# A change to a kernel

A Trainium2 kernel in raw Bass. Each change is traced through the code before it is run; then its result is given, and at the end why.

## The inputs

From the reference program:

~~~python
D_MODEL = 2048
BATCH = 1
SEQ = 256
DEPTH = 1
MIX_WIDTH = D_MODEL
DIFF_WIDTH = MIX_WIDTH // 2
MLA_WIDTH = MIX_WIDTH - DIFF_WIDTH
DH_DIFF = 64
DV_DIFF = 2 * DH_DIFF
H_DIFF = DIFF_WIDTH // DV_DIFF
QK_NOPE = 128
QK_ROPE = 64
QK_HEAD = QK_NOPE + QK_ROPE
V_MLA = 128
H_MLA = MLA_WIDTH // V_MLA
Q_LORA = 512
KV_LORA = 256
ROPE_THETA = 10000.0
D_FF = ((8 * D_MODEL + 3 * 256 - 1) // (3 * 256)) * 256
REL_BUCKETS = 32
REL_MAX_DIST = 128
Q_BLOCK = 128
EPS = 1e-6
Q_DIFF_COLS = H_DIFF * 2 * DH_DIFF
K_DIFF_COLS = H_DIFF * 2 * DH_DIFF
V_DIFF_COLS = H_DIFF * DV_DIFF
IN_COLS = Q_DIFF_COLS + K_DIFF_COLS + V_DIFF_COLS + Q_LORA + KV_LORA + QK_ROPE
MIX_WIDTH_2 = D_MODEL
GROUP_WIDTH = MIX_WIDTH_2 // 4
HEAD_DIM = 128
N_HEADS_PER_MIXER = GROUP_WIDTH // HEAD_DIM
CHUNK = 128
SHORT_CONV = 3
CONFORMER_CONV = 31
POOL_WINDOWS = (2, 4, 8, 16)
POOL_GROUP = GROUP_WIDTH // len(POOL_WINDOWS)
D_FF_2 = ((8 * D_MODEL // 3 + 255) // 256) * 256
PLE_DIM = 256
def setup_inputs(seed=0):
    out = dict(first_inputs(seed))
    for name, value in second_inputs(seed + 1).items():
        if name != "x":
            out[name + "_2"] = value
    return out
def setup_inputs(seed=0):
    import zlib
    import numpy as np
    out = dict(_drawn_inputs(seed))
    spreads = {}
    factors = {'g_norm1': 8.0,
     'g_q_diff': 8.0,
     'g_k_diff': 8.0,
     'lambda_vecs': 8.0,
     'g_subln': 24.021,
     'g_q_a': 8.0,
     'g_kv_a': 8.0,
     'g_q_mla': 8.0,
     'g_k_mla': 8.0,
     'g_norm2': 7.48,
     'sgu_ln_g_2': 49.6,
     'sgu_ln_b_2': 200.0,
     'sgu_b_2': 37.192,
     'cf_conv_b_2': 86.373,
     'cf_ln_g_2': 200.0,
     'cf_ln_b_2': 200.0,
     'norm_ple_g_2': 200.0,
     'norm_mix_g_2': 5.242,
     'pool_w_2': 3.689,
     'pool_scale_2': 8.0,
     'norm_ffn_g_2': 8.0,
     'p_2': 8.0,
     'w_ple_gate_2': 8.0,
     'w_ple_proj_2': 8.0}
    for name, (base, spread) in spreads.items():
        noise = np.random.default_rng([zlib.crc32(name.encode()), seed]).standard_normal(out[name].shape)
        drawn = base * np.exp(spread * noise) if base else spread * noise
        out[name] = __import__('jax').numpy.asarray(drawn.astype(out[name].dtype))
    for name, factor in factors.items():
        out[name] = (out[name] * factor).astype(out[name].dtype)
    return out
~~~

## The kernel

This version passes the check below. Parts that the changes do not touch are left out, as marked.

~~~python
import math
from contextlib import ExitStack
import concourse.bass as bass
import numpy as np
from concourse import mybir
F32 = mybir.dt.float32
F32R = mybir.dt.float32r
I32 = mybir.dt.int32
ALU = mybir.AluOpType
ACT = mybir.ActivationFunctionType
AX = mybir.AxisListType
P = 128
# ... lines 13 to 17 left out
PK = 2
UP = KT // PK
DFF = 5632
FFN_STEPS = DFF // NW
RAW, SPLIT = 6, 3
# ... lines 23 to 51 left out
    exact = half // 2
    n = np.abs(rel)
    large = exact + (np.log(np.maximum(n, 1).astype(np.float32) / np.float32(exact))
                     / np.float32(math.log(REL_MAX_DIST / exact)) * np.float32(half - exact)).astype(np.int32)
    bucket = np.where(rel > 0, half, 0) + np.where(n < exact, n, np.minimum(large, half - 1))
    bucket[2 * S - 1] = 0
    return bucket
def rope_tables():
    inv = (1.0 / (np.float32(10000.0) ** (np.arange(0, ROPE, 2, dtype=np.float32) / np.float32(ROPE)))).astype(np.float32)
    ang = np.arange(S, dtype=np.float32)[:, None] * inv[None, :]
    return np.concatenate([np.cos(ang), np.sin(ang)], axis=1).astype(np.float32)
def pool_matrices():
    s, t = np.arange(S)[:, None], np.arange(S)[None, :]
    out = []
    for w in POOL_WINDOWS:
        inside = ((s <= t) & (s > t - w)).astype(np.float64)
        out.append(inside / np.minimum(t + 1, w) - (s == t))
    return np.stack(out, axis=1).astype(np.float32)
def stages():
    sizes = (("in1", 8 * UP), ("q_b", 3 * 2), ("kv_b", 4), ("out1", 4 * UP),
             ("ffn1", FFN_STEPS * (2 * UP + 4 * 2)), ("in2", 8 * UP), ("out2", 4 * UP),
             ("ffn2", FFN_STEPS * (2 * UP + 4 * 2)), ("ple_g", 4 * UP))
    first, n = {}, 0
    for name, size in sizes:
        first[name] = n
        n += size
    return first, n
FIRST, PIECES = stages()
LO_DVE = FIRST["ffn1"] + AHEAD
LO_MIX, LO_POOL, LO_PLE = FIRST["in2"] + 6, FIRST["ffn2"] + UP, FIRST["ple_g"] + 6
LOW_RANGES = ((LO_DVE, True), (LO_MIX, False), (LO_POOL, True), (LO_PLE, False),
              (PIECES, True))
FFN_PIECES = FFN_STEPS * (2 * UP + 4 * 2)
FFN_HI = 6
CONVENTIONAL = [(part, j) for part in (0, 1) for j in range(2, UP)]
STEP_ORDER = [("c", 0), ("b11", 0), ("c", 1), ("sum_u", 0), ("sum_v", 0), ("b22", 0), ("c", 2), ("sum_w", 0), ("b21", 0), ("c", 3),
              ("sum_z", 0)] + [("c", k) for k in range(4, len(CONVENTIONAL))]
STEP_PIECES = [item for item in STEP_ORDER if item[0] not in ("sum_u", "sum_w", "sum_z")]
M_C0, M_B11, M_C1, M_V, M_B22, M_C2, M_B21, M_C3 = range(8)
LOW_FIRST = M_C3 + 1
GATE_END = 1 + STEP_PIECES.index(("c", UP - 3))
TURN_AFTER = ("c", 4)
SUMS = {"sum_u": 0, "sum_w": 1, "sum_z": 2}
def step_source(m):
    kind, k = STEP_PIECES[m]
    return {"c": CONVENTIONAL[k], "b11": (0, 2 * k), "sum_v": (1, 2 * k), "b22": (1, 2 * k + 1), "b21": (0, 2 * k + 1)}[kind]
def ffn_first(p):
    return next((FIRST[name] for name in ("ffn1", "ffn2") if FIRST[name] <= p < FIRST[name] + FFN_PIECES), None)
def hi_free(p):
# ... lines 101 to 115 stand in the diff
IN1_WOVEN = 3
IN1_BANKS = (0, 2, 4, 2, 0, 2, 0, 2)
LAT_TAIL = 832 - NW
def in1_piece(p):
    if p < UP * IN1_WOVEN:
        return p % IN1_WOVEN, p // IN1_WOVEN
    return p // UP, p % UP
def in1_end(r):
    return 1 + max(p for p in range(8 * UP) if in1_piece(p)[0] == r)
def in1_width(p):
    return LAT_TAIL if in1_piece(p)[0] == 1 else NW
IN2_ORDER = (5, 6, 7, 0, 1, 2, 4, 3)
N_SMALL = 3
N_OUT1, N_OUT2 = 23, 35
N_PLE = 19
MIX_ORDER = (3, 0, 1, 2)
LATE, LATE_TILES = 1, 4
MIX_TILES = [4 * g + k for g in MIX_ORDER for k in range(4)]
OUT2_PIECES = [(u, j) for first, end in ((0, 4), (4, 6), (6, 8)) for u in (0, 1) for j in range(first, end)] + \
    [(u, j) for u in (2, 3) for j in range(UP)]
OUT2_ENDS = (14, 16, 24, 32)
LEAD = 4
AUX = {"cols": (2, 9, 10, 11, 12, 13, 14, 15, 19, 20), "cq": 16, "ckv": 18, "mix1": 21, "gate": 29, "p": 33, "gate2": (34, 35, 40, 41), "h2": (36, 37, 38, 39, 42, 43, 44, 45), "in2": 46, "conf": 54, "pool": 57, "pool_w": 59, "su": 65, "ffn2": 71, "ple": 79}
OPERANDS = {"h1": 0, "cq": 8, "ckv": 10, "mix1": 11, "p": 19, "h2": 20, "in2": 28, "ffn2": 36, "ple": 44}
def aux_bank(b):
    if b in AUX["cols"][:EIGHTHS]:
        return 6
    return 4 + b % (3 if b < AUX["mix1"] else 4)
def aux_before(b):
    return next((k for k in range(b - 1, -1, -1) if aux_bank(k) == aux_bank(b)), None)
def build(nc, io):
    with ExitStack() as ctx:
        def sem(name):
            return ctx.enter_context(nc.semaphore(name))
        base = 16512
        def at(name, kb, shape, dt=F32):
            return nc.alloc_sbuf_tensor_at(name, shape, dt, offset=base + int(kb * 1024))
        x = at("x", 0, [P, TT, D])
        y = at("y", 16, [P, TT, D])
        raw = at("raw", 32, [P, RAW, PK, NW])
        w_lo = at("w_lo", 32, [P, RAW, PK, NW], F32R)
        w_hi = at("w_hi", 56, [P, SPLIT, PK, NW], F32R)
        fm_hi = at("fm_hi", 68, [P, KT, S], F32R)
        fm_lo = at("fm_lo", 84, [P, KT, S], F32R)
        fm_t = at("fm_t", 84, [P, KT, S])
        gate = at("gate", 100, [P, D])
        c_wide = at("c_wide", 100, [P, KT, 32])
        half_rows = at("half_rows", 102, [P, 2, NW])
        folded = at("folded", 189, [P, D])
# ... lines 165 to 259 left out
        def hi_tile(p):
            f = ffn_first(p)
            if f is None:
                return w_hi[:, p % SPLIT, :, :]
            k = (p - f) % FFN_HI
            return w_hi[:, (f + k) % SPLIT, :, :] if k < SPLIT else w_hi_more[k - SPLIT][:, :, :]
# ... lines 266 to 270 left out
        raw_landed = [sem(f"raw_landed{i}") for i in range(RAW)]
        hi_ready, lo_ready, pieces_used = sem("hi_ready"), sem("lo_ready"), sem("pieces_used")
        ada_landed = [sem(f"ada_landed{i}") for i in range(ADA)]
        ada_used, rows_ready, c_ready, ada_folded = sem("ada_used"), sem("rows_ready"), sem("c_ready"), sem("ada_folded")
        gated, h1_ready, lo_dve = sem("gated"), sem("h1_ready"), sem("lo_dve")
# ... lines 276 to 309 left out
        form_summed, form_hi, form_lo, form_used = sem("form_summed"), sem("form_hi"), sem("form_lo"), sem("form_used")
# ... lines 311 to 316 left out
        def sp_block2(sp, piece):
            def units(name, view, order):
                for n, u in enumerate(order):
                    for j in range(UP):
                        p = FIRST[name] + n * UP + j
                        if name == "in2" and (n, j) == (0, RAW):
# ... lines 323 to 328 left out
                        piece(p, p % RAW, view, j, u)
            units("in2", io["w_in_2"], IN2_ORDER)
            for n, (u, j) in enumerate(OUT2_PIECES):
                p = FIRST["out2"] + n
                piece(p, p % RAW, io["w_out_2"], MIX_TILES[j * PK] // PK, u)
# ... lines 334 to 338 left out
            sp.wait_ge(pieces_used, FIRST["ffn2"] + FFN_PIECES)
# ... lines 340 to 348 left out
        def sp_ffn(sp, piece, name, g_view, u_view, d_view, between=None):
            f = FIRST[name]
            for m in range(2 * UP):
                if m == RAW and between:
                    between()
                piece(f + m, (f + m) % RAW, (g_view, u_view)[m // UP], m % UP, 0)
            with sp.Fori(0, FFN_STEPS - 1) as i:
                for m in range(24):
                    p = i * 24 + f + 16 + m
                    slot = (f + 16 + m) % RAW
# ... lines 359 to 364 left out
            for d in range(8):
                p = f + 16 + 24 * (FFN_STEPS - 1) + d
                piece(p, p % RAW, d_view, (FFN_STEPS - 1) * 2 + d % 2, d // 2)
# ... lines 368 to 374 left out
        def _(sp):
            def piece(p, slot, view, j, u, width=NW):
                if not isinstance(p, int) or p >= RAW:
                    sp.wait_ge(pieces_used, p - RAW + 1)
                sp.dma_start(raw[:, slot, :, 0:width], weight_tile(view, u, j, width)).then_inc(raw_landed[slot], 16)
            def weights(p):
                if p < FIRST["q_b"]:
                    r, j = in1_piece(p)
                    u, width = IN1_ORDER[r], in1_width(p)
                    piece(p, p % RAW, io["w_in"], j, u, width)
                elif p < FIRST["kv_b"]:
                    u, j = (p - FIRST["q_b"]) // 2, (p - FIRST["q_b"]) % 2
                    piece(p, p % RAW, io["w_q_b"], j, u)
                elif p < FIRST["out1"]:
                    u = p - FIRST["kv_b"]
                    piece(p, p % RAW, io["w_kv_b"], 0, u)
                else:
                    u, j = (p - FIRST["out1"]) // UP, (p - FIRST["out1"]) % UP
                    piece(p, p % RAW, io["w_out"], j, u)
# ... lines 394 to 411 left out
            for p in range(FIRST["out1"] + RAW):
# ... lines 413 to 436 left out
            for m in range(RAW, 4 * UP):
# ... lines 438 to 449 left out
        def act_block2(env, operand_hi, squares_x, operand_while):
# ... lines 451 to 547 left out
            act_ffn(env, "ffn2", FFN_STEPS, operand_while)
# ... lines 549 to 570 left out
            def scaled(t, first, end):
                act.activation(result[:, t, first:end], result[:, t, first:end], ACT.Copy, scale=x_rstd[:, t:t + 1]).then_inc(last_act, 1)
# ... lines 573 to 580 left out
        def act_ffn(env, name, done, operand_while):
            act, split, splits, split_body = env
            f = FIRST[name]
            a, before = f + 2 * UP, FFN_STEPS - 1 if done else 0
# ... lines 585 to 598 left out
            def sum_hi(i, k, summed):
                act.wait_ge(form_summed, i * 4 + 4 * before + summed)
                act.activation(sum_w_hi[k][:, :, :], sum_raw[k][:, :, :], ACT.Copy).then_inc(form_hi, 1)
            def forms(i):
                split_body(i, a, 24, (M_C0, M_B11))
                sum_hi(i, 0, 1)
                split_body(i, a, 24, (M_C1,))
                act.wait_ge(form_summed, i * 4 + 4 * before + 2)
                split_body(i, a, 24, (M_V, M_B22, M_C2))
                act.wait_ge(pieces_used, i * 24 + a + M_B11 + 1)
# ... lines 609 to 611 left out
                split_body(i, a, 24, (M_B21, M_C3))
# ... lines 613 to 622 left out
            with act.Fori(0, FFN_STEPS - 2) as i:
                split_body(i, a, 24, range(LOW_FIRST, 14))
# ... lines 625 to 629 left out
            i = FFN_STEPS - 2
            split_body(i, a, 24, range(LOW_FIRST, 14))
# ... lines 632 to 637 left out
            p = a + 24 * (FFN_STEPS - 1)
# ... lines 639 to 644 left out
        def _(act):
            def split(p, like, rounds, width=NW):
                slot = like % RAW
# ... lines 648 to 650 left out
                act.activation(hi_tile(like)[:, :, 0:width], raw[:, slot, :, 0:width], ACT.Copy).then_inc(hi_ready, 1)
            def splits(a, b, width=NW):
                for p in range(a, min(b, PIECES)):
                    split(p, p, 16 * (p // RAW + 1), width)
            def split_body(i, a, body, which):
                for m in which:
                    p = a + m
                    split(i * body + p, p, i * (16 * (body // RAW)) + 16 * (p // RAW + 1))
            def operand_hi(dst, gain, banks, first_bank, start=0, shift=None):
                for k in range(start, banks):
# ... lines 661 to 663 left out
                    for kt in (2 * k, 2 * k + 1):
                        src, scale = bank[:, kt % 2 * S:(kt % 2 + 1) * S], gain[:, kt:kt + 1]
                        if shift is None:
# ... lines 667 to 670 left out
            def squares_x(before, u):
                act.wait_ge(x_cols, before + u + 1)
# ... lines 673 to 676 left out
            def operand_while(p, unit_pieces, before, bank, gain, late=True, ahead=0):
                if not ahead:
                    splits(p + AHEAD, p + 2 * unit_pieces + AHEAD)
                for u in range(4):
                    squares_x(before, u)
# ... lines 682 to 709 left out
            def part_splits(a, b):
                for p in range(a, b):
                    split(p, p, 16 * (p // RAW + 1), in1_width(p) if p < FIRST["q_b"] else NW)
# ... lines 713 to 833 left out
                        if p < f - 3:
                            embedding_hi(p - 98 - AHEAD)
                    embedding_hi(2)
                    embedding_hi(3)
                cols = slice(u * NW, (u + 1) * NW)
                for t in range(TT):
                    if u == 3 and t == 1:
                        splits(f, f + 1)
                    act.wait_ge(x_ready, u + 1 + (t if u == 3 else 0))
                    last = act.activation(y[:, t, cols], x[:, t, cols], ACT.Square, accum_out=x_sq[:, 4 * t + u:4 * t + u + 1])
                last.then_inc(sumsq_act, 1)
                if u == 1:
                    operand_hi(p_hi, unit_gain, 1, AUX["p"])
            def embedding_unit(u):
                act.wait_ge(emb_summed, u + 1)
                act.wait_ge(unit_read, N_PLE + u)
                for t in range(TT):
                    last = act.activation(emb_first[:, t, u * NW:(u + 1) * NW], ps[:, 2 * ((N_PLE + u) % 2) + t, :], ACT.Copy, scale=0.5)
                last.then_inc(unit_read, 1)
            act.wait_ge(rstd_ready, 2)
            scale_second(0)
            scale_second(1)
            embedding_unit(0)
            embedding_unit(1)
            operand_hi(fm_hi, gain2, 2, AUX["h2"], shift=shift2)
            embedding_unit(2)
            splits(f + 1, f + 2)
            operand_hi(fm_hi, gain2, 4, AUX["h2"], 2, shift2)
            embedding_unit(3)
            splits(f + 2, f + 3)
            scale_second(2)
            scale_second(3)
            splits(f + AHEAD, f + AHEAD + 1)
            operand_hi(fm_hi, gain2, 6, AUX["h2"], 4, shift2)
            splits(f + AHEAD + 1, f + AHEAD + 2)
            operand_hi(fm_hi, gain2, 8, AUX["h2"], 6, shift2)
            splits(f + AHEAD + 2, f + 2 * AHEAD)
            act_ffn(act_ffn_env, "ffn1", 0, operand_while)
            act_block2(act_ffn_env, operand_hi, squares_x, operand_while)
        def pool_block2(pool, rests, rest_loop):
            rests(FIRST["in2"] + AHEAD, LO_MIX)
            pool.wait_ge(block2_landed, 5 * 16)
            pool.affine_select(out=sgu_rows[:, :, :], in_=sgu_rows[:, :, :], compare_op=ALU.is_ge, fill=0.0, base=0,
                               pattern=[[0, 4], [-1, P]], channel_multiplier=1).then_inc(sgu_masked, 1)
            pool.wait_ge(part_hi, 5)
            pool.wait_ge(part_lo, 2)
            pool.tensor_tensor(mix_lo[:, 4:8, :], part[:, 0, :, :], mix_hi[:, 4:8, :], ALU.subtract).then_inc(part_lo, 1)
            pool_ffn(rests, rest_loop, pool, "ffn2", LO_POOL - FIRST["ffn2"], True)
            rests(FIRST["ple_g"] + AHEAD, LO_PLE)
# ... lines 883 to 895 stand in the diff
        def _(pool):
            def mla_operands():
                half, steps = ROPE // 2, [0]
                def stepped(ins):
                    steps[0] += 1
                    ins.then_inc(mla_step, 1)
                    pool.wait_ge(mla_step, steps[0])
                def rope_gains(g):
                    cos, sin = cs[:, :, 0:half], cs[:, :, half:ROPE]
                    g1 = g[:, 0:half].unsqueeze(1).to_broadcast([P, TT, half])
                    g2 = g[:, half:ROPE].unsqueeze(1).to_broadcast([P, TT, half])
                    for k, (a, b) in enumerate(((cos, g1), (sin, g2), (cos, g2), (sin, g1))):
                        last = pool.tensor_tensor(turn[:, k, :, 0:half], a, b, ALU.mult)
                    stepped(last)
                def spread(width, t):
                    return rstd[:, 16 + 8 * t:24 + 8 * t].unsqueeze(2).to_broadcast([P, HEADS, width])
                pool.wait_ge(mla_rstd, 1)
                rope_gains(gk_rope)
                rt = rope_t[:, :, 0:TT * half].rearrange("p a (t c) -> p a t c", t=TT)
                k1, k2 = lat[:, :, 768:768 + half], lat[:, :, 768 + half:832]
                for o, (a, b, op) in enumerate((((k1, 0), (k2, 1), ALU.subtract), ((k2, 2), (k1, 3), ALU.add))):
                    pool.tensor_tensor(rt[:, 0], a[0], turn[:, a[1], :, 0:half], ALU.mult)
                    stepped(pool.tensor_tensor(rt[:, 1], b[0], turn[:, b[1], :, 0:half], ALU.mult))
                    stepped(pool.tensor_tensor(rope_k[:, :, o * half:(o + 1) * half], rt[:, 0], rt[:, 1], op))
                rope_gains(gq_rope)
                for t in range(TT):
                    pool.tensor_tensor(k_pe[:, t, :, :], rope_k[:, t, :].unsqueeze(1).to_broadcast([P, HEADS, ROPE]),
                                       spread(ROPE, t), ALU.mult)
                    pool.tensor_tensor(kv_mla[:, t, :, 0:NOPE], kv_mla[:, t, :, 0:NOPE], spread(NOPE, t), ALU.mult)
                rt = rope_t[:, :, :].rearrange("p a (h c) -> p a h c", h=HEADS)
                for t in range(TT):
                    x1, x2 = q_mla[:, t, :, NOPE:NOPE + half], q_mla[:, t, :, NOPE + half:QK]
                    for o, (a, b, op) in enumerate((((x1, 0), (x2, 1), ALU.subtract), ((x2, 2), (x1, 3), ALU.add))):
                        pool.tensor_tensor(rt[:, 0], a[0], turn[:, a[1], t, 0:half].unsqueeze(1).to_broadcast([P, HEADS, half]), ALU.mult)
                        stepped(pool.tensor_tensor(rt[:, 1], b[0], turn[:, b[1], t, 0:half].unsqueeze(1).to_broadcast([P, HEADS, half]),
                                                   ALU.mult))
                        stepped(pool.tensor_tensor(q_pe[:, t, :, o * half:(o + 1) * half], rt[:, 0], rt[:, 1], op))
                pool.sem_inc(mla_ready, 1)
            def rest(p, like, width=NW):
                slot = like % RAW
                pool.wait_ge(hi_ready, p + 1)
                pool.tensor_tensor(w_lo[:, slot, :, 0:width], raw[:, slot, :, 0:width], hi_tile(like)[:, :, 0:width],
                                   ALU.subtract).then_inc(lo_ready, 1)
            def rests(a, b, width=NW):
                for p in range(a, min(b, PIECES)):
                    rest(p, p, width)
            def rest_loop(i, a, body, which):
                for m in which:
                    rest(i * body + a + m, a + m)
# ... lines 945 to 961 left out
            pool_ffn(rests, rest_loop, pool, "ffn1", LO_DVE - FIRST["ffn1"], False)
            pool_block2(pool, rests, rest_loop)
        def dve_block2(env):
# ... lines 965 to 996 left out
            for k in range(2):
                bank = aux()
                dve.wait_ge(part_hi, k + 1)
                for e in range(2):
                    g = 2 * k + e
                    last = dve.scalar_tensor_tensor(mix_lo[:, 12 + g, :], bank[:, e * S:(e + 1) * S], col_b[:, 48 + g:49 + g],
                                                    mix_hi[:, 12 + g, :], ALU.mult, ALU.subtract)
# ... lines 1004 to 1028 left out
            for t in range(TT):
                for h in range(4):
                    k = 4 * t + h
                    v = z[:, t, 512 + h * P:512 + (h + 1) * P]
                    last = dve.tensor_scalar(v, v, mean_var[:, k, 0:1], rstd[:, k:k + 1], ALU.subtract, ALU.mult)
# ... lines 1034 to 1076 left out
            for k in range(2):
                bank = aux()
                dve.wait_ge(part_hi, 2 + k + 1)
                link(dve.scalar_tensor_tensor(mix_lo[:, 2 * k:2 * k + 2, :].rearrange("p k t -> p (k t)"), bank, 0.5,
                                              mix_hi[:, 2 * k:2 * k + 2, :].rearrange("p k t -> p (k t)"), ALU.mult, ALU.subtract))
# ... lines 1082 to 1118 left out
            dve.scalar_tensor_tensor(mix_lo[:, 8:12, :].rearrange("p k t -> p (k t)"), conf, 0.5,
                                     mix_hi[:, 8:12, :].rearrange("p k t -> p (k t)"), ALU.mult, ALU.subtract).then_inc(part_lo, 1)
# ... lines 1121 to 1138 left out
            dve_ffn(env, "ffn2", FFN_STEPS, col_b[:, 16:32])
# ... lines 1140 to 1175 left out
        def dve_ffn(env, name, done, next_gain):
            dve, link = env["dve"], env["link"]
            f = FIRST[name]
            a, before = f + 2 * UP, FFN_STEPS - 1 if done else 0
            def mix_operands():
                full = sum_raw[0][:, :, :].rearrange("p k n -> p (k n)").rearrange("p (k t) -> p k t", t=S)
                first, second = slice(0, P), slice(P, S)
                link(dve.tensor_tensor(full, fm_hi[:, 0:4, :], fm_lo[:, 0:4, :], ALU.add))
                link(dve.tensor_tensor(mixed_tiles[:, 1, :, :], full[:, 0:2, second], full[:, 2:4, second], ALU.subtract))
                link(dve.tensor_tensor(mixed_tiles[:, 2, :, :], mixed_tiles[:, 1, :, :], full[:, 0:2, first], ALU.subtract))
                dve.tensor_tensor(mixed_tiles[:, 3, :, :], full[:, 0:2, first], full[:, 0:2, second], ALU.subtract)
                link(dve.tensor_tensor(mixed_tiles[:, 0, :, :], mixed_tiles[:, 2, :, :], full[:, 2:4, first], ALU.add))
                dve.sem_inc(mixed_raw, 1)
                dve.wait_ge(mixed_hi_ready, 2 if done else 1)
                dve.tensor_tensor(mixed_lo[:, :, :, :], mixed_tiles[:, :, :, :], mixed_hi[:, :, :, :], ALU.subtract).then_inc(mixed_lo_ready, 1)
            def hidden_of(j, up):
                dve.wait_ge(silu_step, j + 1)
                if done:
                    for t in range(TT):
                        last = dve.scalar_tensor_tensor(hidden[:, t, :], silu_t[:, t, :], x_gate[:, t:t + 1], up[:, t, :], ALU.mult, ALU.mult)
                else:
                    last = dve.scalar_tensor_tensor(hidden[:, :, :], silu_t[:, :, :], 0.5, up, ALU.mult, ALU.mult)
                last.then_inc(hidden_ready, 1)
            def silu_first():
                dve.wait_ge(tanh_done, done + 1)
                dve.scalar_tensor_tensor(silu_t[:, :, :], silu_t[:, :, :], 1.0, ps[:, 0:2, :], ALU.add, ALU.mult).then_inc(silu_step, 1)
                dve.wait_ge(silu_step, done + 1)
                dve.sem_inc(gate_read, 1)
                dve.wait_ge(pieces_used, a)
                if done:
                    dve.wait_ge(hidden_turned, done)
                hidden_of(done, ps[:, 2:4, :])
            def gate_sums(i):
                dve.wait_ge(pieces_used, i * 24 + a + GATE_END)
                for t in range(TT):
                    last = dve.tensor_tensor(sums[:, t, :], ps[:, t, :], sums[:, t, :], ALU.add)
                last.then_inc(gate_read, 1)
                dve.wait_ge(gate_read, i + done + 2)
            def silu(i):
                dve.wait_ge(tanh_done, i + done + 2)
                dve.scalar_tensor_tensor(silu_t[:, :, :], silu_t[:, :, :], 1.0, sums[:, 0:2, :], ALU.add, ALU.mult).then_inc(silu_step, 1)
            def up_sums(i):
                dve.wait_ge(pieces_used, i * 24 + a + 2 * UP)
                for t in range(TT):
                    last = dve.tensor_tensor(sums[:, 2 + t, :], ps[:, 2 + t, :], sums[:, 2 + t, :], ALU.add)
                last.then_inc(up_read, 1)
                dve.wait_ge(up_read, i + before + 1)
                dve.wait_ge(hidden_turned, i + done + 1)
                hidden_of(i + done + 1, sums[:, 2:4, :])
            def drain_forms(i):
                dve.wait_ge(form_used, i * 3 + 3 * before + 3)
                dve.wait_ge(sum_copied, i + before + 1)
                dve.tensor_tensor(sums[:, 1, :], ps[:, 7, :], sums[:, 0, :], ALU.add).then_inc(drain_step, 1)
                dve.wait_ge(drain_step, i * 2 + 2 * before + 1)
                dve.tensor_tensor(sums[:, 2, :], ps[:, 5, :], sums[:, 1, :], ALU.subtract).then_inc(drain_step, 1)
                dve.wait_ge(drain_step, i * 2 + 2 * before + 2)
                dve.tensor_tensor(sums[:, 1, :], sums[:, 1, :], ps[:, 6, :], ALU.add)
                dve.tensor_tensor(sums[:, 3, :], sums[:, 2, :], ps[:, 6, :], ALU.subtract).then_inc(drained, 1)
                dve.wait_ge(drained, i + before + 1)
            def hidden_lo(n, hi=hid_hi, lo=hid_lo, bank=4):
                dve.wait_ge(hid_hi_ready, n)
                dve.tensor_tensor(lo[:, :, :].rearrange("p k t -> p (k t)"), ps[:, bank:bank + 2, :].rearrange("p b t -> p (b t)"),
                                  hi[:, :, :].rearrange("p k t -> p (k t)"), ALU.subtract).then_inc(hid_lo_ready, 1)
# ... lines 1239 to 1248 stand in the diff
            def piece_raw(m):
                return raw[:, (a + m) % RAW, :, :]
            def summed(i, n):
                dve.wait_ge(form_summed, i * 4 + 4 * before + n)
            def forms(i, adds=None):
                if adds:
                    adds(2)
                dve.wait_ge(form_used, i * 3 + 3 * before + 1)
# ... lines 1257 to 1281 stand in the diff
                m = i * 4 + 4 * done + d
                dve.wait_ge(pieces_used, i * 24 + a + 18 + 2 * d)
                dve.wait_ge(down_read, LEAD + m - 3)
                cols, to = slice(d * NW, (d + 1) * NW), x if done else ungated
                for t in range(TT):
                    last = dve.tensor_tensor(to[:, t, cols], ps[:, 4 + 2 * (d % 2) + t, :], to[:, t, cols], ALU.add)
                last.then_inc(down_read, 1)
            def settle(d):
                cols = slice(d * NW, (d + 1) * NW)
                dve.wait_ge(down_read, LEAD + (FFN_STEPS - 2) * 4 + d + 1)
                link(dve.tensor_tensor(ungated[:, :, cols], ungated[:, :, cols], gate2[:, cols].unsqueeze(1).to_broadcast([P, TT, NW]), ALU.mult))
                link(dve.tensor_tensor(x[:, :, cols], x[:, :, cols], ungated[:, :, cols], ALU.add))
            def add_last(d, end):
                m = 4 * (done + FFN_STEPS - 1) + d
                dve.wait_ge(pieces_used, end)
                cols, b = slice(d * NW, (d + 1) * NW), 2 * ((d + 1) % 2)
                if not done:
                    for t in range(TT):
                        last = dve.tensor_tensor(ps[:, b + t, :], ps[:, b + t, :], gate2[:, cols], ALU.mult)
                    last.then_inc(gated, 1)
                    dve.wait_ge(gated, d + 1)
                dve.wait_ge(down_read, LEAD + m - 3)
                for t in range(TT):
                    last = dve.tensor_tensor(x[:, t, cols], ps[:, b + t, :], x[:, t, cols], ALU.add)
                last.then_inc(down_read, 1)
                dve.wait_ge(down_read, LEAD + m + 1)
                dve.sem_inc(x_cols, 1)
            def step_body(i):
                drain_forms(i)
                hidden_lo(i + done + 1)
                gate_sums(i)
                silu(i)
                up_sums(i)
                add_step(i, 0)
                add_step(i, 1)
            mix_operands()
            if not done:
                dve.wait_ge(emb_spilled, 16)
                link(dve.memset(ungated[:, :, :], 0.0))
            silu_first()
            forms(0)
            with dve.Fori(0, FFN_STEPS - 2) as i:
                step_body(i)
                forms(i + 1, lambda d: add_step(i, d))
            i = FFN_STEPS - 2
            step_body(i)
            hidden_lo(i + done + 2, last_hi, last_lo, 0)
            if not done:
                settle(0)
            add_step(i, 2)
# ... lines 1332 to 1337 left out
            p = a + 24 * (FFN_STEPS - 1)
# ... lines 1339 to 1344 left out
        def _(dve):
            counts = {"step": 0, "aux": 0, "stage": OPERANDS["cq"], "low": LO_MIX}
# ... lines 1347 to 1383 left out
            def operand_lo(hi, lo, gain, banks, start=0):
                for k in range(start, banks):
# ... lines 1386 to 1388 left out
                    for kt in (2 * k, 2 * k + 1):
                        last = dve.scalar_tensor_tensor(lo[:, kt, :], bank[:, kt % 2 * S:(kt % 2 + 1) * S], gain[:, kt:kt + 1],
                                                        hi[:, kt, :], ALU.mult, ALU.subtract)
# ... lines 1392 to 1394 left out
            def h2_lo(k):
# ... lines 1396 to 1405 left out
                dve.tensor_tensor(fm_lo[:, 2 * k:2 * k + 2, :].rearrange("p k t -> p (k t)"), stage[:, k % 4, :],
                                  fm_hi[:, 2 * k:2 * k + 2, :].rearrange("p k t -> p (k t)"), ALU.subtract).then_inc(stage_lo, 1)
            def rest(p):
                slot, width = p % RAW, in1_width(p) if p < FIRST["q_b"] else NW
                dve.wait_ge(hi_ready, p + 1)
                dve.tensor_tensor(w_lo[:, slot, :, 0:width], raw[:, slot, :, 0:width], hi_tile(p)[:, :, 0:width],
                                  ALU.subtract).then_inc(lo_dve, 1)
# ... lines 1413 to 1421 left out
            def lows(end):
                for p in range(counts["low"], end):
                    rest(p)
                counts["low"] = max(counts["low"], end)
                if end == LO_POOL:
                    counts["low"] = LO_PLE
# ... lines 1428 to 1440 left out
            def h1_lo(k):
                dve.wait_ge(stage_hi, k + 1)
                dve.tensor_tensor(fm_lo[:, 2 * k:2 * k + 2, :], fm_t[:, 2 * k:2 * k + 2, :], fm_hi[:, 2 * k:2 * k + 2, :],
                                  ALU.subtract).then_inc(stage_lo, 1)
# ... lines 1445 to 1447 left out
            def copy_unit(r, end, dst, width=NW, scale=None, bank=None):
                dve.wait_ge(pieces_used, end)
                for t in range(TT):
                    src = ps[:, (2 * (r % 2) if bank is None else bank) + t, 0:width]
                    if scale is None:
# ... lines 1453 to 1494 left out
            link(dve.tensor_tensor(lam[:, 0:1], lam[:, 1:2], lam[:, 0:1], ALU.subtract))
# ... lines 1496 to 1660 left out
            def embedding_lo(u):
                dve.wait_ge(emb_hi_ready, u + 1)
                dve.tensor_tensor(emb_w_lo[u][:, :, :], emb_raw[u][:, :, :], emb_w_hi[u][:, :, :], ALU.subtract).then_inc(emb_lo_ready, 1)
# ... lines 1664 to 1724 left out
        def pe_block2(env, counts):
            pe, fill, turn_tiles, turn_y, product, unit, unit_by_tiles = (env[k] for k in ("pe", "fill", "turn_tiles", "turn_y", "product", "unit", "unit_by_tiles"))
            f = FIRST["in2"]
            def z_unit(n, part=None):
                if n == 0:
                    pe.wait_ge(down_read, LEAD + 4 * FFN_STEPS - 1)
# ... lines 1731 to 1792 left out
            def out_part(u, first, part):
                unit(N_OUT2 - 4 + u, mix_hi, mix_lo, KT, o + first - part.start // PK, mixers=True, part=part)
# ... lines 1795 to 1814 left out
            pe_ffn(env, "ffn2", FFN_STEPS, N_OUT2, AUX["ple"], OPERANDS["ffn2"])
            g, after = FIRST["ple_g"], OPERANDS["ple"]
            pe.wait_ge(down_read, LEAD + 2 * 4 * FFN_STEPS - 1)
# ... lines 1818 to 1823 left out
        def pe_ffn(env, name, done, units, aux_before, operand_after):
            pe, product = env["pe"], env["product"]
            f = FIRST[name]
            a, before = f + 2 * UP, FFN_STEPS - 1 if done else 0
# ... lines 1828 to 1834 left out
                    env["turn_y"](2, 4, 8)
                product(fm_hi, fm_lo, KT, f, banks, NW, f, operand_after, part=range(early.stop, KT))
            def turn_hidden(n, bank=4):
                pe.wait_ge(hidden_ready, n)
                for k in range(4):
                    for t in range(TT):
                        last = pe.transpose(ps[:, bank + k // 2, k % 2 * S + t * P:k % 2 * S + (t + 1) * P],
                                            hidden[:, t, k * P:(k + 1) * P], ident[:, :])
                last.then_inc(hidden_turned, 1)
            def low_wait(i, m):
                by_dve, count = low_count(a + m)
                pe.wait_ge(lo_dve if by_dve else lo_ready, i * LOWS_A_STEP[by_dve] + count)
            def three_passes(bank, h, l, wh, wl, start, stop):
                for k, (left, right) in enumerate(((h, wh), (l, wh), (h, wl))):
                    last = pe.matmul(bank, left, right, start=start and k == 0, stop=stop and k == 2)
                return last
            def piece_tiles(m, kt):
                return hi_tile(a + m)[:, kt, :], w_lo[:, (a + m) % RAW, kt, :]
            def conventional(i, m, k):
                part, j = CONVENTIONAL[k]
                low_wait(i, m)
                for e in range(PK):
                    kt = PK * j + e
                    wh, wl = piece_tiles(m, e)
                    for t in range(TT):
                        first = (k == 0 or part == 1 and t == 1 and CONVENTIONAL[k - 1][0] == 0) and e == 0
                        final = j == UP - 1 and e == PK - 1
                        last = three_passes(ps[:, 2 * part + t, :], fm_hi[:, kt, t * P:(t + 1) * P], fm_lo[:, kt, t * P:(t + 1) * P],
                                            wh, wl, first, final)
                last.then_inc(pieces_used, 1)
            def form(bank, operands, weights, start, stop):
                for e in range(PK):
                    h, l = operands(e)
                    wh, wl = weights(e)
                    last = three_passes(ps[:, bank, :], h, l, wh, wl, start and e == 0, stop and e == PK - 1)
                return last
            def plain(kt, t):
                return lambda e: (fm_hi[:, kt + e, t * P:(t + 1) * P], fm_lo[:, kt + e, t * P:(t + 1) * P])
            def mixture(k):
                return lambda e: (mixed_hi[:, k, e, :], mixed_lo[:, k, e, :])
            def sum_tiles(k):
                return lambda e: (sum_w_hi[k][:, e, :], sum_w_lo[k][:, e, :])
            def sum_wait(i, k):
                pe.wait_ge(form_lo, i * 3 + 3 * before + k + 1)
            def gate_up(i):
                pe.wait_ge(gate_read, i + done + 1)
                for kind, k in STEP_ORDER:
                    m = STEP_PIECES.index((kind, k)) if (kind, k) in STEP_PIECES else None
                    if kind == "c":
# ... lines 1884 to 1889 stand in the diff
                        sum_wait(i, 0)
                        form(5, mixture(1), sum_tiles(0), True, True).then_inc(form_used, 1)
                    elif kind == "sum_v":
                        pe.wait_ge(down_read, LEAD + i * 4 + 4 * done)
                        low_wait(i, m)
# ... lines 1895 to 1906 stand in the diff
                        sum_wait(i, 2)
                        form(1, plain(2, 1), sum_tiles(2), False, False).then_inc(form_used, 1)
                    if (kind, k) == TURN_AFTER:
                        pe.wait_ge(drained, i + before + 1)
                        turn_hidden(i + done + 1)
                pe.wait_ge(hid_lo_ready, i + done + 1)
            def down(i, ds=range(4)):
                for d in ds:
                    pe.wait_ge(down_read, LEAD + i * 4 + 4 * done + d - 1)
                    b = 4 + 2 * (d % 2)
                    for kt in range(4):
                        m = 16 + 2 * d + kt // PK
                        if kt % PK == 0:
                            low_wait(i, m)
                        wh, wl = piece_tiles(m, kt % PK)
                        for t in range(TT):
                            last = three_passes(ps[:, b + t, :], hid_hi[:, kt, t * P:(t + 1) * P], hid_lo[:, kt, t * P:(t + 1) * P],
                                                wh, wl, kt == 0, kt == 3)
                        if kt % PK == PK - 1:
                            last.then_inc(pieces_used, 1)
            gate_first()
            product(fm_hi, fm_lo, KT, f + UP, (ps[:, 2, :], ps[:, 3, :]), NW)
            pe.wait_ge(aux_drained, aux_before)
            pe.wait_ge(mixed_lo_ready, 2 if done else 1)
            with pe.Fori(0, FFN_STEPS - 2) as i:
                gate_up(i)
                down(i)
            i = FFN_STEPS - 2
            gate_up(i)
            down(i, range(0, 2))
            turn_hidden(i + done + 2, 0)
            down(i, range(2, 4))
            m, p = 4 * (done + FFN_STEPS - 1), a + 24 * (FFN_STEPS - 1)
            pe.wait_ge(hid_lo_ready, done + FFN_STEPS)
            for d in range(4):
                if d >= 2:
                    pe.wait_ge(down_read, LEAD + m + d - 1)
                    env["turn_x"](8 if done else 0, d - 2)
                b = 2 * ((d + 1) % 2)
                product(last_hi, last_lo, 4, p + 2 * d, (ps[:, b, :], ps[:, b + 1, :]), NW, p + 2 * d)
            env["turn_x"](8 if done else 0, 2)
        @block.tensor
        def _(pe):
            counts = {"aux": 0}
            def fill():
                b = counts["aux"]
                counts["aux"] += 1
                before = aux_before(b)
                if before is not None:
                    pe.wait_ge(aux_drained, before + 1)
# ... lines 1957 to 1971 left out
            def product(hi, lo, kts, p, banks, width=NW, like=None, operand_after=None, mixers=False, part=None, tiles=range(TT)):
                like = p if like is None else like
                for kt in part or range(kts):
# ... lines 1975 to 1978 left out
                    if kt % PK == 0:
                        if operand_after is not None:
                            pe.wait_ge(stage_lo, operand_after + kt // 2 + 1)
                        by_dve, count = low_count(piece)
                        pe.wait_ge(lo_dve if by_dve else lo_ready, p + (kt // PK + count - piece))
                    wh, wl = hi_tile(piece)[:, kt % PK, 0:width], w_lo[:, piece % RAW, kt % PK, 0:width]
# ... lines 1985 to 1991 left out
            def unit(r, hi, lo, kts, p, width=NW, operand_after=None, mixers=False, part=None):
                if r >= 2 and (part is None or part.start == 0):
# ... lines 1994 to 2043 left out
            def turn_x(before, u):
                pe.wait_ge(x_cols, before + u + 1)
# ... lines 2046 to 2235 left out
def by_ada_pieces(w):
    out = []
    for first, end, part in ADA_GROUPS:
        v = w.reshape(KT, P, 6, D)[:, :, first:end]
# ... lines 2240 to 2242 left out
        elif part is None:
# ... lines 2244 to 2292 left out
~~~

## The check

Each version is built for the chip and then run in the instruction-level simulator with its race detector on. The run must end, and the outputs must be finite and agree with the reference within bounds. A version can fail by a data race, a semaphore race, a deadlock, NaN or inf, wrong values, a read of memory that it has not written, or a refusal by the build. The simulator fills memory that was never written with NaN and refuses most reads of bytes that still belong to an earlier tile.

## Change 1, to the kernel above

~~~diff
--- before.py
+++ after.py
@@ -101,15 +101,12 @@
     f = ffn_first(p)
     return p + 1 - (FFN_HI if f is not None and p - f >= FFN_HI else SPLIT)
 def low_by_dve(p):
-    f = ffn_first(p)
-    if f is not None and f + 2 * UP <= p < f + FFN_PIECES - UP:
-        return M_B11 <= (p - f - 2 * UP) % 24 <= M_C3
     return next(by_dve for end, by_dve in LOW_RANGES if p < end)
 LOW_COUNTS, low_totals = [], {True: 0, False: 0}
 for low_piece in range(PIECES):
     low_totals[low_by_dve(low_piece)] += 1
     LOW_COUNTS.append((low_by_dve(low_piece), low_totals[low_by_dve(low_piece)]))
-LOWS_A_STEP = {True: M_C3, False: 24 - M_C3}
+LOWS_A_STEP = {True: 0, False: 24}
 def low_count(p):
     return LOW_COUNTS[p]
 IN1_ORDER = (6, 7, 0, 1, 2, 3, 4, 5)
@@ -883,13 +880,9 @@
         def pool_ffn(rests, rest_loop, pool, name, first, done):
             f = FIRST[name]
             a, before = f + 2 * UP, FFN_STEPS - 1 if done else 0
-            rests(f + first, a + M_B11)
-            with pool.Fori(0, FFN_STEPS - 2) as i:
-                pool.wait_ge(form_lo, i * 3 + 3 * (before + 1))
-                rest_loop(i, a, 24, range(LOW_FIRST, 24 + M_B11))
-            i = FFN_STEPS - 2
-            pool.wait_ge(form_lo, i * 3 + 3 * (before + 1))
-            rest_loop(i, a, 24, range(LOW_FIRST, 24))
+            rests(f + first, a)
+            with pool.Fori(0, FFN_STEPS - 1) as i:
+                rest_loop(i, a, 24, range(24))
             p = a + 24 * (FFN_STEPS - 1)
             rests(p, p + UP + AHEAD)
         @block.gpsimd
@@ -1239,10 +1232,6 @@
             def landed(i, m):
                 p = a + m
                 dve.wait_ge(raw_landed[p % RAW], i * (16 * (24 // RAW)) + 16 * (p // RAW + 1))
-            def low(i, m):
-                p = a + m
-                dve.wait_ge(hi_ready, i * 24 + p + 1)
-                dve.tensor_tensor(w_lo[:, p % RAW, :, :], raw[:, p % RAW, :, :], hi_tile(p), ALU.subtract).then_inc(lo_dve, 1)
             def sum_low(i, k):
                 dve.wait_ge(form_hi, i * 3 + 3 * before + k + 1)
                 dve.tensor_tensor(sum_w_lo[k][:, :, :], sum_raw[k][:, :, :], sum_w_hi[k][:, :, :], ALU.subtract).then_inc(form_lo, 1)
@@ -1257,25 +1246,17 @@
                 landed(i, M_B11)
                 landed(i, M_V)
                 dve.tensor_tensor(sum_raw[0][:, :, :], piece_raw(M_B11), piece_raw(M_V), ALU.add).then_inc(form_summed, 1)
-                low(i, M_B11)
                 if adds:
                     adds(3)
-                low(i, M_C1)
                 landed(i, M_B22)
                 dve.tensor_tensor(piece_raw(M_V), piece_raw(M_V), piece_raw(M_B22), ALU.add).then_inc(form_summed, 1)
                 summed(i, 1)
                 dve.tensor_tensor(sum_raw[1][:, :, :], sum_raw[0][:, :, :], piece_raw(M_B22), ALU.add).then_inc(form_summed, 1)
                 sum_low(i, 0)
-                summed(i, 2)
-                low(i, M_V)
-                low(i, M_B22)
-                low(i, M_C2)
                 landed(i, M_B21)
                 summed(i, 3)
                 dve.tensor_tensor(sum_raw[2][:, :, :], sum_raw[1][:, :, :], piece_raw(M_B21), ALU.add).then_inc(form_summed, 1)
                 sum_low(i, 1)
-                low(i, M_B21)
-                low(i, M_C3)
                 summed(i, 4)
                 sum_low(i, 2)
             def add_step(i, d):
@@ -1884,6 +1865,7 @@
                         conventional(i, m, k)
                     elif kind == "b11":
                         pe.wait_ge(down_read, LEAD + i * 4 + 4 * done - 1)
+                        pe.wait_ge(form_summed, i * 4 + 4 * before + 1)
                         low_wait(i, m)
                         form(4, plain(0, 0), lambda e: piece_tiles(m, e), True, True).then_inc(pieces_used, 1)
                     elif kind == "sum_u":
@@ -1895,12 +1877,14 @@
                         form(6, mixture(3), lambda e: piece_tiles(m, e), True, True).then_inc(pieces_used, 1)
                     elif kind == "b22":
                         pe.wait_ge(hidden_ready, i + done + 1)
+                        pe.wait_ge(form_summed, i * 4 + 4 * before + 3)
                         low_wait(i, m)
                         form(2, mixture(0), lambda e: piece_tiles(m, e), True, False).then_inc(pieces_used, 1)
                     elif kind == "sum_w":
                         sum_wait(i, 1)
                         form(7, mixture(2), sum_tiles(1), True, True).then_inc(form_used, 1)
                     elif kind == "b21":
+                        pe.wait_ge(form_summed, i * 4 + 4 * before + 4)
                         low_wait(i, m)
                         form(0, plain(2, 0), lambda e: piece_tiles(m, e), False, False).then_inc(pieces_used, 1)
                     else:
~~~

### Trace

1. The hunks, in order.
 - Hunk 1: `low_by_dve` loses its FFN clause, so the step pieces B11 to C3 are counted on `lo_ready` (Pool) instead of `lo_dve`. `LOWS_A_STEP` goes from {True: 7, False: 17} to {True: 0, False: 24}.
 - Hunk 2: `pool_ffn` runs `rests(f + first, a)`, then 10 trips of `rest_loop` over m = 0..23. It drops `pool.wait_ge(form_lo, ...)`. It touches `raw`, `w_lo`, `hi_ready` and `lo_ready`.
 - Hunk 3: DVE's `low` helper is removed (`w_lo`, `lo_dve`, a wait on `hi_ready`).
 - Hunk 4: in DVE `forms`, the calls `low(i, M_B11)`, `low(i, M_C1)`, `low(i, M_V)`, `low(i, M_B22)`, `low(i, M_C2)`, `low(i, M_B21)`, `low(i, M_C3)` and one `summed(i, 2)` go.
 - Hunk 5: PE waits for `form_summed` +1 before b11.
 - Hunk 6: PE waits for `form_summed` +3 before b22 and +4 before b21.

2. Counts from hunk 1. DFF is 5632 and NW is 512 (the `in1`/`q_b` slices and PSUM banks agree), so FFN_STEPS is 11. The step pieces are C0=0, B11=1, C1=2, V=3, B22=4, C2=5, B21=6, C3=7. With the clause gone, `LOW_RANGES` gives `(LO_MIX, False)` for every piece from f+AHEAD of ffn1, and `(LO_PLE, False)` from `LO_POOL` = f+2·… in ffn2 (its first UP pieces are DVE's). One trip on Pool makes 24 increments of `lo_ready`, and `low_wait` adds i·24 to `lo_ready` and nothing to `lo_dve`. At trip 0, m=1, the target is the static count for a+1. At trip 5 it is that plus 120, and at trip 9 plus 216. After 10 trips Pool stands at a+240, where `rests(p, p + UP + AHEAD)` starts. The old split was 7+17=24, so nothing is lowered twice or missed.

3. Does Pool wait for the right high part? `rest(i * body + a + m, a + m)` waits `hi_ready >= i*24 + a + m + 1`. ACT increments `hi_ready` once per piece in order: C0 and B11, then C1, then V, B22, C2, then B21, C3, then 8 upward. The target is exact for each m. The operands are SBUF tensors, which Pool may read; no PSUM is involved.

4. PE's new waits, taken as deadlock suspects. `form_summed` receives four increments a step: sum_raw[0], V+B22, sum_raw[1], sum_raw[2]. PE at b11 of step 0 needs 1, which needs V landed: piece a+3, whose slot is free when `pieces_used >= a-2`. PE has used a+1 pieces by then, so the load can issue. For b22 (target 3), B22 is a+4 and its load needs `pieces_used >= a-1`; met. For b21 (target 4), piece a+6 shares the slot of a+0 and needs `pieces_used >= a+1`; C0 has been used. DVE's `form_used` target of 3i+1 implies one increment outside the printed steps; lines there are left out, and the change leaves that count alone. The printed lines form no cycle.

5. What memory does lowering write? `raw = at("raw", 32, [P, RAW, PK, NW])` and `w_lo = at("w_lo", 32, [P, RAW, PK, NW], F32R)` are the same bytes. Lowering a piece is in place: `w_lo[slot] = raw[slot] - hi`. After it, the raw weights of that slot no longer exist. Every reader of `piece_raw(m)` must therefore be finished before piece m is lowered.

6. Who reads `piece_raw`? DVE reads B11 and V for sum_raw[0]; V and B22 for the in-place V+B22; B22 for sum_raw[1]; B21 for sum_raw[2]. Previously `low(i, M_B11)` followed the first sum on DVE's own queue, which is strict FIFO, and `low(i, M_B22)` followed sum_raw[1], the latter completed through `sum_low(i, 0)` and the low chain. Moving those writes to Pool removes that order. The Trainium skill's architecture page says that engines run in parallel and synchronize only through semaphores, so a Pool write needs one.

7. Is there such a semaphore for B11? Pool's only wait is `hi_ready >= i*24 + a + 2`. ACT produces that in `split_body(i, a, 24, (M_C0, M_B11))`, the first line of its `forms`, before `sum_hi` waits for `form_summed`. Lines 648 to 650 of `split` are left out, but `split` is the generic routine for all pieces and receives only the landing count; the printed part holds nothing about the sums. So ACT can release B11 before DVE has summed it.

8. Step 0 of ffn1 by hand. B11 is a+1; its load may issue once `pieces_used >= a-4`. ACT splits it, `hi_ready` reaches a+2, and Pool executes m=1 over slot (a+1)%6. DVE must first get through `mix_operands`, `silu_first` with its `dve.wait_ge(pieces_used, a)`, and then `landed(0, M_V)`, piece a+3, loaded two pieces later. Only then does it read `piece_raw(M_B11)`. Nothing makes Pool hold back for it.

9. A middle trip, forming step i+1. B11 is a+24(i+1)+1 and may load once piece a+24i+19 has been used. DVE first does `adds(2)`, whose wait is `pieces_used >= i*24 + a + 22`, then needs V, which reuses the slot of piece 21. Pool can write B11's slot while DVE is still held there. The last formed step, i=9, has the same shape.

10. Do PE's new waits close this? `pe.wait_ge(form_summed, i * 4 + 4 * before + 1)` holds back PE's read and so the reload of the slot by SP. Pool does not wait on PE for this lowering, so the wait comes after the damage and orders a different pair.

11. V: ACT waits for `form_summed` +2 before `split_body(... (M_V, M_B22, M_C2))`. Pool's `hi_ready` target for V therefore follows both the first sum and the in-place V+B22 write. V is closed by that ACT line.

12. B22: ACT's same wait is +2, while the read `sum_raw[1] = sum_raw[0] + piece_raw(M_B22)` carries increment +3. Pool may overwrite slot B22 once `hi_ready` counts B22, with +3 still pending. A second unordered pair, narrower in time.

13. B21: its read gives +4. The lines of ACT before `split_body(i, a, 24, (M_B21, M_C3))`, 609 to 611, are left out; whether they wait for +4 stays undecided. The dropped Pool wait on `form_lo` protected nothing else visible here, since `hi_ready` orders pieces 8 upward.

14. Weighing. The B11 overlap occurs first in ffn1 and has no ordering edge on any schedule: Pool writes `w_lo` over bytes that DVE reads as `raw`. The likely order also gives sum_raw[0] a residual in place of B11, hence wrong finite sums, but the race detector meets the unordered pair before any output is compared. The forecast is a data race on the raw/w_lo slot of B11 in the first step of ffn1.

Verdict before the run: it fails with a data race (chance of passing: 4 in 100).

### Result

The version read memory that it had not written, or went out of bounds.

~~~text
RuntimeError: Attempt to read data for sbuf tensor raw_51 (id: 8) accessed memory that's potentially conflicting with
  - w_lo_52 (line 149, 
~~~

## Trying a fix

Steps 5 to 8 found this fault: `raw_51` and `w_lo_52` (line 149, where the message is cut) share bytes, which Pool lowers before DVE sums B11. Step 12's B22 and step 13's B21 need the same order, so Pool must wait for `form_summed` +1, +3 and +4.

~~~diff
--- before.py
+++ after.py
@@ -883,5 +883,8 @@
             rests(f + first, a)
             with pool.Fori(0, FFN_STEPS - 1) as i:
-                rest_loop(i, a, 24, range(24))
+                for start, end, summed in ((0, M_B11, 0), (M_B11, M_B22, 1), (M_B22, M_B21, 3), (M_B21, 24, 4)):
+                    if summed:
+                        pool.wait_ge(form_summed, i * 4 + 4 * before + summed)
+                    rest_loop(i, a, 24, range(start, end))
             p = a + 24 * (FFN_STEPS - 1)
             rests(p, p + UP + AHEAD)
~~~

Each raw piece that DVE sums is now lowered after its last read; V stays covered by the +2 wait of ACT. The new risk is deadlock. The sum for +1 needs pieces of the previous step that Pool has already lowered, +3 needs `pieces_used` a-1, and +4 needs only C0 used, so no cycle shows. Left-out lines of ACT and the dropped `form_lo` wait could still hide a second fault. Chance of passing: 85 in 100.

The patched version passed the check.

The run confirms Pool's waits for `form_summed` +1, +3 and +4 together, though none alone and not on a chip. The patch cures the fault; Pool can no longer lower those pieces ahead of the sums. PE's three added waits are now redundant. The +4 wait may repeat an order that ACT already gives, as ACT's lines 609 to 611 are left out. The message names the two tensors but no piece, so it does not show that B11 rather than B22 or B21 was the refused read. The forecast's "+4 needs only C0 used" is false: `sum_low(i, 0)` stands before that sum and waits for `form_hi`.

## Why change 1 failed

The deciding rule comes from the overlay of `raw` and `w_lo` in the code and from the Trainium skill's architecture page: engines order their work only through semaphores, so the engine that writes in place must itself be ordered after every reader of the old bytes.

In the kernel before the change, `low(i, M_B11)` and `low(i, M_B22)` stood behind those reads on DVE's own queue, and `low(i, M_B21)` behind the sum that reads B21. The kernel could go wrong on a chip too (not run): the sum could take a residual for the weight.

The trace in hindsight. Steps 5 to 9 reached the cause; step 14 chose the wrong class. It says "the race detector meets the unordered pair before any output is compared". That weighed the detector against wrong values only and never against the stated refusal of bytes that belong to an earlier tile. Step 5 already had the two names on one address, and steps 8 and 9 had Pool's write free to go ahead of DVE's wait for V.

Step 6 is wrong that `sum_low(i, 0)` and the low chain completed the sum into `sum_raw[1]`: before `low(i, M_B22)` they wait for `form_hi` and `hi_ready`, and no printed wait there asks for `form_summed` +3. That read stood ahead of the write on DVE's queue.

Step 2 leaves `LO_POOL` unfinished; the code gives `FIRST["ffn2"] + UP`. Its counts of 7, 17 and 24 recount correctly.

Step 12's B22 gap is real and is closed in the patched version, where Pool waits for +3. B21, left undecided in step 13, waits for +4 there; the run does not show whether that wait was needed. V gets no wait of its own on Pool and stays ordered through ACT, as step 11 says.

To carry over. When an in-place write over an aliased buffer moves to another engine, list every remaining reader of the old name and find the semaphore chain that orders the writer itself after that read; a wait on a third engine orders the pair only if the writer in turn waits for something which that engine does after its wait. If the write likely comes first, expect this simulator to refuse the stale-name read.
